# A change to a kernel

A Trainium2 kernel in Tile. Each change is traced through the code before it is run; then its result is given, and at the end why.

## The inputs

From the reference program:

~~~python
D_MODEL = 2048
BATCH = 1
SEQ = 256
DEPTH = 2
N_META = 16
MIX_WIDTH = D_MODEL
V_DIM = 128
QK_NOPE = 128
QK_ROPE = 64
QK_DIM = QK_NOPE + QK_ROPE
ATT_HEADS = (MIX_WIDTH // 2) // V_DIM
ATT_WIDTH = ATT_HEADS * V_DIM
Q_LORA = 512
KV_LORA = 256
HY_WIDTH = MIX_WIDTH - ATT_WIDTH
HY_ORDER = 2
SHORT_CONV = 3
FILT_EMB = 33
FILT_BANDS = (FILT_EMB - 1) // 2
FILT_ORDER = 64
DECAY_TARGET = 1e-2
FAST_DECAY_PCT = 0.3
SLOW_DECAY_PCT = 1.5
D_FF = -(-8 * D_MODEL // (3 * 256)) * 256
ROPE_THETA = 10000.0
Q_BLOCK = 128
EPS = 1e-6
IN_COLS = Q_LORA + KV_LORA + QK_ROPE + (HY_ORDER + 1) * HY_WIDTH
kernel_name = 'hybrid_mla_hyena_encoder'
_drawn_inputs = setup_inputs
def setup_inputs(seed: int = 0) -> dict:
    key = jax.random.key(seed)
    ks = jax.random.split(key, 32)
    def nrm(k, shape, scale):
        return jax.random.normal(k, shape, jnp.float32) * scale
    return {
        'x': nrm(ks[0], (BATCH, SEQ, D_MODEL), 1.0),
        'meta_tokens': nrm(ks[1], (N_META, D_MODEL), 1.0),
        'norm_mix_g': 1.0 + nrm(ks[2], (DEPTH, D_MODEL), 0.02),
        'w_in': nrm(ks[3], (DEPTH, D_MODEL, IN_COLS), D_MODEL ** -0.5),
        'q_lat_g': 1.0 + nrm(ks[4], (DEPTH, Q_LORA), 0.02),
        'kv_lat_g': 1.0 + nrm(ks[5], (DEPTH, KV_LORA), 0.02),
        'w_uq': nrm(ks[6], (DEPTH, Q_LORA, ATT_HEADS * QK_DIM), Q_LORA ** -0.5),
        'w_ukv': nrm(ks[7], (DEPTH, KV_LORA, ATT_HEADS * (QK_NOPE + V_DIM)), KV_LORA ** -0.5),
        'q_norm_g': 1.0 + nrm(ks[8], (DEPTH, QK_DIM), 0.02),
        'k_norm_g': 1.0 + nrm(ks[9], (DEPTH, QK_DIM), 0.02),
        'conv_w': nrm(ks[10], (DEPTH, SHORT_CONV, (HY_ORDER + 1) * HY_WIDTH), SHORT_CONV ** -0.5),
        'conv_b': nrm(ks[11], (DEPTH, (HY_ORDER + 1) * HY_WIDTH), 0.02),
        'filt_w1': nrm(ks[12], (DEPTH, FILT_EMB, FILT_ORDER), FILT_EMB ** -0.5),
        'filt_b1': nrm(ks[13], (DEPTH, FILT_ORDER), 0.1),
        'filt_freq1': 1.0 + nrm(ks[14], (DEPTH, FILT_ORDER), 0.1),
        'filt_w2': nrm(ks[15], (DEPTH, FILT_ORDER, FILT_ORDER), FILT_ORDER ** -0.5),
        'filt_b2': nrm(ks[16], (DEPTH, FILT_ORDER), 0.1),
        'filt_freq2': 1.0 + nrm(ks[17], (DEPTH, FILT_ORDER), 0.1),
        'filt_w3': nrm(ks[18], (DEPTH, FILT_ORDER, 2 * HY_WIDTH), FILT_ORDER ** -0.5),
        'hy_skip': nrm(ks[19], (DEPTH, HY_WIDTH), 1.0),
        'attn_out_g': 1.0 + nrm(ks[20], (DEPTH, ATT_WIDTH), 0.02),
        'hy_out_g': 1.0 + nrm(ks[21], (DEPTH, HY_WIDTH), 0.02),
        'w_out': nrm(ks[22], (DEPTH, MIX_WIDTH, D_MODEL), MIX_WIDTH ** -0.5),
        'norm_ffn_g': 1.0 + nrm(ks[23], (DEPTH, D_MODEL), 0.02),
        'w_gate': nrm(ks[24], (DEPTH, D_MODEL, D_FF), D_MODEL ** -0.5),
        'w_up': nrm(ks[25], (DEPTH, D_MODEL, D_FF), D_MODEL ** -0.5),
        'w_down': nrm(ks[26], (DEPTH, D_FF, D_MODEL), D_FF ** -0.5),
    }
def setup_inputs(seed=0):
    import zlib
    import numpy as np
    out = dict(_drawn_inputs(seed))
    spreads = {}
    factors = {'q_lat_g': 4.885,
     'q_norm_g': 5.168,
     'k_norm_g': 4.579,
     'attn_out_g': 3.438,
     'hy_out_g': 3.797,
     'norm_ffn_g': 3.564}
    for name, (base, spread) in spreads.items():
        noise = np.random.default_rng([zlib.crc32(name.encode()), seed]).standard_normal(out[name].shape)
        drawn = base * np.exp(spread * noise) if base else spread * noise
        out[name] = __import__('jax').numpy.asarray(drawn.astype(out[name].dtype))
    for name, factor in factors.items():
        out[name] = (out[name] * factor).astype(out[name].dtype)
    return out
~~~

## The kernel

This version passes the check below.

~~~python
import math
from contextlib import ExitStack
import concourse.bass as bass
import concourse.tile as tile
from concourse import mybir
from concourse.masks import make_identity
from concourse._compat import with_exitstack
F32 = mybir.dt.float32
F32R = mybir.dt.float32r
AF = mybir.ActivationFunctionType
ALU = mybir.AluOpType
AX = mybir.AxisListType
P = 128
T = 272
NM = 16
KT = 16
NL = 2
DFF_T = 44
FF_CHUNKS = ((0, 16), (16, 16), (32, 12))
HEADS = 8
EPS = 1e-6
SCALE = 192.0 ** -0.5
C_GM, C_GF, C_GQL, C_GKL = 0, 16, 32, 36
C_QN, C_QR, C_QRS, C_KN, C_KR, C_KRS = 38, 39, 40, 41, 42, 43
C_W0, C_W1, C_W2, C_CB = 44, 68, 92, 116
C_AG, C_HG = 140, 148
C_B1, C_F1, C_B2, C_F2 = 156, 157, 158, 159
C_T0 = 160
NP = 161
TS = 306
NR = 18
RAW_BUFS = 3
SPLIT_W = 512
SPLIT_BUFS = 6
HEAP = 112
GB = 3
CHAINS = ("dma", "hi", "lo")
PREP = 2
NEARLY = 2
QV = 3
SCHED = (
    dict(lat=1, nets=0, pair=(4, 4, 11, 11), tab=16, conv=(14, 15, 17, 18), gq=1, gp=2, gt=3, gl=1, gw=2, gm=1, gf=3, gk=2, gu=3, gy=2, uw=(1, 3), fe=1),
    dict(lat=0, nets=0, pair=(2, 6, 9, 11), tab=14, conv=(12, 17, 17, 22), gq=2, gp=2, gt=1, gl=1, gw=2, gm=1, gf=1, gk=2, gu=2, gy=2, uw=(1,), fe=1),
)
@with_exitstack
def tile_hybrid_encoder(ctx: ExitStack, tc: tile.TileContext, a: dict):
    nc = tc.nc
    PS = bass.MemoryType.PSUM
    cpool = ctx.enter_context(tc.tile_pool(name="cpool", bufs=1))
    heap = ctx.enter_context(tc.tile_pool(name="heap", bufs=HEAP))
    rawp = ctx.enter_context(tc.tile_pool(name="rawp", bufs=RAW_BUFS))
    hip = ctx.enter_context(tc.tile_pool(name="hip", bufs=SPLIT_BUFS))
    lop = ctx.enter_context(tc.tile_pool(name="lop", bufs=SPLIT_BUFS))
    smallp = ctx.enter_context(tc.tile_pool(name="smallp", bufs=24))
    remp = ctx.enter_context(tc.tile_pool(name="remp", bufs=4))
    psg = ctx.enter_context(tc.tile_pool(name="psg", bufs=GB, space=PS))
    psa = ctx.enter_context(tc.tile_pool(name="psa", bufs=8 - GB, space=PS))
    MM = nc.tensor.matmul
    TR = nc.tensor.transpose
    chains = {}
    def chain(key, bi):
        if key in CHAINS:
            if key in chains:
                tc.add_manual_dep(
                    bi.ins, chains[key],
                    mybir.DependencyInfo(mybir.DependencyClass.NoSync, mybir.DependencyReason.DATA),
                    reason="stream order")
            chains[key] = bi.ins.name
        return bi
    uid = [0]
    def nm(s):
        uid[0] += 1
        return f"{s}_{uid[0]}"
    def HT(name, dt=F32):
        return heap.tile([P, T], dt, tag="t1", name=nm(name))
    def SM(name):
        return smallp.tile([P, 1], F32, tag="s1", name=nm(name))
    def PG(name):
        return psg.tile([P, 512], F32, tag="g", name=nm(name))
    def PA(name):
        return psa.tile([P, 512], F32, tag="a", name=nm(name))
    ident = cpool.tile([P, P], F32, name="ident")
    make_identity(nc, ident)
    ones = cpool.tile([P, P], F32, name="ones")
    nc.gpsimd.memset(ones, 1.0)
    epsb = cpool.tile([P, 1], F32, name="epsb")
    nc.gpsimd.memset(epsb, EPS)
    par = cpool.tile([P, NL * NP], F32, name="par")
    nc.scalar.dma_start(out=par, in_=a["par"])
    cosT = cpool.tile([P, T], F32, name="cosT")
    sinT = cpool.tile([P, T], F32, name="sinT")
    def pc(l, c):
        return par[:, l * NP + c : l * NP + c + 1]
    hq = [cpool.tile([P, 4, T], F32, name=f"h{q}") for q in range(4)]
    h = [hq[m // 4][:, m % 4, :] for m in range(KT)]
    def split(hi, lo, src, g=None, chained=False, pool=False):
        if g is None:
            h_ = nc.scalar.copy(out=hi, in_=src)
            l_ = (nc.gpsimd if pool else nc.vector).tensor_tensor(
                out=lo, in0=src, in1=hi.bitcast(F32), op=ALU.subtract)
            if chained:
                chain("hi", h_)
                if not pool:
                    chain("lo", l_)
        else:
            nc.scalar.activation(hi, src, AF.Copy, scale=g)
            nc.vector.scalar_tensor_tensor(
                out=lo, in0=src, scalar=g, in1=hi.bitcast(F32), op0=ALU.mult, op1=ALU.subtract
            )
    def load(src, rows, width, name):
        t = HT(name)
        nc.sync.dma_start(out=t[:rows, :width], in_=src)
        return t
    def load_raw(src, ncols, name):
        raw = rawp.tile([P, 2048], F32, tag="raw", name=nm(name))
        chain("dma", nc.sync.dma_start(out=raw[:, :ncols], in_=src))
        return raw
    class Parts:
        def __init__(self, src, ncols, name, pool=()):
            self.tiles, self.name = [], name
            if src is None:
                return
            raw = load_raw(src, ncols, name)
            for c in range(0, ncols, SPLIT_W):
                self.more(raw, c, min(SPLIT_W, ncols - c), c // SPLIT_W in pool)
        def more(self, raw, c, w, pool=False):
            hi = hip.tile([P, SPLIT_W], F32R, tag="hi", name=nm(self.name + "h"))
            lo = lop.tile([P, SPLIT_W], F32R, tag="lo", name=nm(self.name + "l"))
            split(hi[:, :w], lo[:, :w], raw[:, c : c + w], chained=True, pool=pool)
            self.tiles.append((hi, lo))
        def at(self, c, n=P):
            hi, lo = self.tiles[c // SPLIT_W]
            o = c % SPLIT_W
            return hi[:, o : o + n], lo[:, o : o + n]
    def mm3(ps, lh, ll, rh, rl, first, last):
        MM(ps, lhsT=lh, rhs=rh, start=first, stop=False)
        MM(ps, lhsT=lh, rhs=rl, start=False, stop=False)
        MM(ps, lhsT=ll, rhs=rh, start=False, stop=last)
    def gemm_tile(ps, src, nk, xs, t0, name, pool=()):
        parts = Parts(src, nk * P, name, pool)
        for k in range(nk):
            wh, wl = parts.at(k * P)
            xh, xl = xs[k]
            mm3(ps[:, : T - t0], wh, wl, xh[:, t0:T], xl[:, t0:T], k == 0, k == nk - 1)
    def rstd(acc, n, t0, name, more=None):
        w = slice(t0, T)
        ps = PA(name + "s")
        MM(ps[:, : T - t0], lhsT=ones, rhs=acc[:, w], start=True, stop=more is None)
        if more is not None:
            MM(ps[:, : T - t0], lhsT=ones, rhs=more[:, w], start=False, stop=True)
        t = HT(name + "r")
        rsqrt(t, HT(name + "r0"), HT(name + "m"), ps[:, : T - t0], w, n)
        return t
    def rsqrt(t, r0, m, psw, w, n):
        nc.scalar.activation(t[:, w], psw, AF.Ln, bias=epsb[:, 0:1], scale=1.0 / n)
        nc.scalar.activation(r0[:, w], t[:, w], AF.Exp, scale=-0.5)
        nc.vector.tensor_scalar(out=m[:, w], in0=psw, scalar1=1.0 / n, scalar2=EPS,
                                op0=ALU.mult, op1=ALU.add)
        nc.scalar.activation(t[:, w], r0[:, w], AF.Square)
        nc.vector.scalar_tensor_tensor(out=t[:, w], in0=t[:, w], scalar=-0.5, in1=m[:, w],
                                       op0=ALU.mult, op1=ALU.mult)
        nc.vector.scalar_tensor_tensor(out=t[:, w], in0=t[:, w], scalar=1.5, in1=r0[:, w],
                                       op0=ALU.add, op1=ALU.mult)
    class Sum2:
        def __init__(self, name):
            self.acc = self.more = None
            self.name = name
        def add(self, src, t0=0, eng=None, pool_sq=False):
            w = slice(t0, T)
            sq = HT(self.name + "q")
            if pool_sq:
                nc.gpsimd.tensor_tensor(out=sq[:, w], in0=src, in1=src, op=ALU.mult)
            else:
                nc.scalar.activation(sq[:, w], src, AF.Square)
            if self.acc is None:
                self.acc = sq
            else:
                (eng or nc.gpsimd).tensor_tensor(out=self.acc[:, w], in0=self.acc[:, w], in1=sq[:, w], op=ALU.add)
    class Normed:
        def __init__(self, l, gcol, t0, name):
            self.l, self.gcol, self.t0, self.name = l, gcol, t0, name
            self.x = []
            self.sum = Sum2(name)
        def split(self, m):
            w = slice(self.t0, T)
            hi, lo = HT(self.name + "h", F32R), HT(self.name + "l", F32R)
            split(hi[:, w], lo[:, w], h[m][:, w], pc(self.l, self.gcol + m))
            self.x.append((hi, lo))
        def square(self, m):
            self.sum.add(h[m][:, self.t0 : T], self.t0)
        def add(self, m):
            self.split(m)
            self.square(m)
        def rstd(self):
            return rstd(self.sum.acc, 2048, self.t0, self.name, self.sum.more)
    TWO_PI = 2.0 * math.pi
    TP_HI = 6.28125
    TP_LO = TWO_PI - TP_HI
    MAGIC = 1.5 * 2.0 ** 23
    last_fn = [None]
    def ln_exp_tables():
        with tc.issue_after(last_fn[0].ins):
            nc.scalar.preload_act_table_set("natural_log_exp_and_others")
    fw = cpool.tile([64, NL * P], F32, name="fw")
    zT = cpool.tile([64, T], F32, name="zT")
    st = [[cpool.tile([P, TS], F32R, name=f"st{i}_{l}") for i in range(2)] for l in range(NL)]
    def sine(ps, l, cb, cf):
        x, k = HT("sx"), HT("sk")
        x, k = x[:64], k[:64]
        nc.vector.tensor_scalar(out=x, in0=ps, scalar1=pc(l, cb)[:64], scalar2=pc(l, cf)[:64],
                                op0=ALU.add, op1=ALU.mult)
        nc.vector.tensor_scalar(out=k, in0=x, scalar1=1.0 / TWO_PI, scalar2=MAGIC,
                                op0=ALU.mult, op1=ALU.add)
        nc.vector.tensor_scalar(out=k, in0=k, scalar1=MAGIC, scalar2=None, op0=ALU.subtract)
        nc.vector.scalar_tensor_tensor(out=x, in0=k, scalar=-TP_HI, in1=x, op0=ALU.mult, op1=ALU.add)
        nc.vector.scalar_tensor_tensor(out=x, in0=k, scalar=-TP_LO, in1=x, op0=ALU.mult, op1=ALU.add)
        nc.vector.tensor_scalar(out=x, in0=x, scalar1=3.1415925, scalar2=-3.1415925,
                                op0=ALU.min, op1=ALU.max)
        last_fn[0] = nc.scalar.activation(k, x, AF.Sin)
        return k
    def filter_nets():
        h1, h2 = [], []
        for l in range(NL):
            ps = PA("f1")
            MM(ps[:64, :T], lhsT=fw[:33, l * P : l * P + 64], rhs=zT[:33], start=True, stop=True)
            h1.append(sine(ps[:64, :T], l, C_B1, C_F1))
        yield
        for l in range(NL):
            ps = PA("f2")
            MM(ps[:64, :T], lhsT=fw[:64, l * P + 64 : (l + 1) * P], rhs=h1[l], start=True, stop=True)
            h2.append(sine(ps[:64, :T], l, C_B2, C_F2))
        ln_exp_tables()
        yield
        for l in range(NL):
            st1, st2 = st[l]
            nc.gpsimd.memset(st1.bitcast(F32), 0.0)
            nc.gpsimd.memset(st2.bitcast(F32), 0.0)
            for d, e, n in ((0, 0, 265), (265, 256, 9), (288, 265, 7), (297, 265, 7)):
                src, o = h2[l][:, e : e + n], slice(d, d + n)
                nc.scalar.copy(out=st1[:64, o], in_=src)
                nc.scalar.copy(out=st2[:64, o], in_=src)
                nc.vector.tensor_tensor(out=st1[64:, o], in0=src, in1=st1[:64, o].bitcast(F32), op=ALU.subtract)
        yield
    nx = Normed(0, C_GM, 0, "nm")
    pre = [PG("pre") for _ in range(3)]
    raws = [rawp.tile([P, 2048], F32, tag="raw", name=nm("first")) for _ in range(3)]
    for q in range(4):
        for m in ((0, 2), (2, 4)) if q == 0 else ((0, 4),):
            nc.sync.dma_start(out=hq[q][:, m[0] : m[1], :], in_=a["xT"][:, 4 * q + m[0] : 4 * q + m[1], :])
            if m[0] == 0:
                for b in range(3):
                    nc.sync.dma_start(out=raws[b][:, 512 * q : 512 * (q + 1)],
                                      in_=a["w_in"][0, b][:, 512 * q : 512 * (q + 1)])
    nc.scalar.preload_act_table_set("natural_log_exp_and_others")
    parts = [Parts(None, 0, "pre") for _ in range(3)]
    odd = Sum2("nm")
    for q in range(4):
        for m in range(4 * q, 4 * q + 4):
            nx.split(m)
        for b in range(3):
            parts[b].more(raws[b], 512 * q, 512, b == PREP)
        for m in range(4 * q, 4 * q + 4):
            if m % 2:
                odd.add(h[m], 0, nc.gpsimd, True)
            else:
                nx.sum.add(h[m], 0, nc.vector)
        for k in range(4 * q, 4 * q + 4):
            for b in range(3):
                wh, wl = parts[b].at(k * P)
                mm3(pre[b][:, :T], wh, wl, nx.x[k][0], nx.x[k][1], k == 0, k == KT - 1)
    nx.sum.more = odd.acc
    nc.scalar.dma_start(out=fw, in_=a["fw"])
    nc.scalar.dma_start(out=zT[:33], in_=a["zT"])
    nc.scalar.dma_start(out=cosT, in_=a["cosT"])
    nc.scalar.dma_start(out=sinT, in_=a["sinT"])
    CH = ((0, 128), (128, 240), (240, 272))
    def drive(fill, threads):
        live, todo = [], sorted(threads, key=lambda x: x[0])
        i = 0
        done = False
        while not done or live or todo:
            if not done:
                done = next(fill, "end") == "end"
            while todo and (todo[0][0] <= i or done):
                live.append(todo.pop(0)[1])
            live = [t for t in live if next(t, "end") != "end"]
            i += 1
    for l in range(NL):
        last = l == NL - 1
        sched = SCHED[l]
        def gap(key):
            for _ in range(sched[key]):
                yield
        q0 = NM if last else 0
        w = slice(q0, T)
        NT = T - q0
        qch = ((16, 144), (144, 272)) if last else ((16, 144), (144, 272), (0, 16))
        r1 = nx.rstd()
        xs = nx.x
        def w_in(b, t0, name):
            if l == 0 and b < 3:
                return pre[b]
            ps = (PA if l == 0 and b < 7 else PG)(name)
            gemm_tile(ps, a["w_in"][l, b], KT, xs, t0, name, sched["uw"] if name == "u" else ())
            return ps
        def latent(b0, n, t0, name, raws=None, s=None, pss=None):
            w = slice(t0, T)
            raws = [] if raws is None else raws
            s = s or Sum2(name)
            for i in range(n):
                ps = pss[i] if pss else w_in(b0 + i, t0, name)
                c = HT(name + "c")
                nc.vector.tensor_tensor(out=c[:, w], in0=ps[:, : T - t0], in1=r1[:, w], op=ALU.mult)
                s.add(c[:, w], t0)
                raws.append(c)
            return raws, s
        def latent_norm(raws, s, t0, gcol, width, name):
            w = slice(t0, T)
            r = rstd(s.acc, width, t0, name)
            out = []
            for i, c in enumerate(raws):
                nc.vector.scalar_tensor_tensor(out=c[:, w], in0=c[:, w], scalar=pc(l, gcol + i),
                                               in1=r[:, w], op0=ALU.mult, op1=ALU.mult)
                hi, lo = HT(name + "h", F32R), HT(name + "l", F32R)
                split(hi[:, w], lo[:, w], c[:, w])
                out.append((hi, lo))
            return out
        SW = ((0, 32), (32, 0), (64, 96), (96, 64))
        def rope_tables(cg, cgs):
            cg_, sg_ = HT("cg"), HT("sg")
            nc.gpsimd.tensor_scalar(out=cg_, in0=cosT, scalar1=pc(l, cg), scalar2=None, op0=ALU.mult)
            nc.gpsimd.tensor_scalar(out=sg_, in0=sinT, scalar1=pc(l, cgs), scalar2=None, op0=ALU.mult)
            return cg_, sg_
        def rope(src, tabs, t0):
            w = slice(t0, T)
            xsw, o = HT("rs"), HT("ro")
            for d, s in SW:
                nc.scalar.copy(out=xsw[d : d + 32, w], in_=src[s : s + 32])
            nc.vector.tensor_tensor(out=o[:, w], in0=src, in1=tabs[0][:, w], op=ALU.mult)
            nc.gpsimd.tensor_tensor(out=xsw[:, w], in0=xsw[:, w], in1=tabs[1][:, w], op=ALU.mult)
            nc.gpsimd.tensor_tensor(out=o[:, w], in0=o[:, w], in1=xsw[:, w], op=ALU.add)
            return o
        at = {}
        amix = [None] * HEADS
        sum_a = Sum2("sa")
        vs = [[None] * 4 for _ in CH]
        qps = [w_in(3 + i, q0, "ql") for i in range(NEARLY)] if l == 0 else []
        kvc, kvs = latent(0, 2, 0, "kv")
        kr = HT("kr")
        ps = w_in(2, 0, "kr")
        kvl = latent_norm(kvc, kvs, 0, C_GKL, 256, "kv")
        nc.vector.tensor_tensor(out=kr, in0=ps[:, :T], in1=r1, op=ALU.mult)
        qlc, qls = [], Sum2("ql")
        if qps:
            latent(3, NEARLY, q0, "ql", qlc, qls, qps)
        latent(3 + len(qps), QV - len(qps), q0, "ql", qlc, qls)
        parts = Parts(a["w_v"][l], 2048, "wv")
        for c, (c0, c1) in enumerate(CH):
            n = c1 - c0
            for half in range(2):
                ps = PA("v")
                for k in range(2):
                    wh, wl = parts.at(k * 1024 + half * 512, 512)
                    lh, ll = kvl[k][0][:, c0:c1], kvl[k][1][:, c0:c1]
                    MM(ps[:n], lhsT=lh, rhs=wh, start=k == 0, stop=False)
                    MM(ps[:n], lhsT=lh, rhs=wl, start=False, stop=False)
                    MM(ps[:n], lhsT=ll, rhs=wh, start=False, stop=k == 1)
                for j in range(2):
                    src = ps[:n, j * 256 : (j + 1) * 256]
                    hi = HT("vh", F32R)
                    nc.scalar.copy(out=hi[:n, :256], in_=src)
                    if c == 2:
                        nc.scalar.copy(out=hi[n : 2 * n, :256], in_=src)
                        lo = hi[2 * n : 3 * n]
                    else:
                        lo = HT("vl", F32R)
                    nc.vector.tensor_tensor(out=lo[:n, :256], in0=src, in1=hi[:n, :256].bitcast(F32), op=ALU.subtract)
                    vs[c][2 * half + j] = (hi, lo)
        latent(3 + QV, 4 - QV, q0, "ql", qlc, qls)
        def latents():
            at["qla"] = latent_norm(qlc, qls, q0, C_GQL, 512, "ql")
            ktab = rope_tables(C_KR, C_KRS)
            at["qtab"] = rope_tables(C_QR, C_QRS)
            krot = rope(kr, ktab, 0)
            khi, klo = HT("krh", F32R), HT("krl", F32R)
            split(khi, klo, krot)
            at["krot"] = (khi, klo)
            at["krsq"] = HT("krsq")
            nc.scalar.activation(at["krsq"], kr, AF.Square)
            yield
        def softmax(ps, n, rk, rq, name):
            mx, sm = SM("mx"), SM("sm")
            p = HT(name)
            nc.vector.tensor_tensor(out=p[:n], in0=ps[:n, :T], in1=rk[:n], op=ALU.mult)
            nc.vector.tensor_reduce(out=mx[:n], in_=p[:n], axis=AX.X, op=ALU.max)
            nc.vector.tensor_scalar(out=mx[:n], in0=mx[:n], scalar1=rq[1][:n], scalar2=None, op0=ALU.mult)
            nc.scalar.activation(p[:n], p[:n], AF.Exp, bias=mx[:n], scale=rq[0][:n], accum_out=sm[:n])
            nc.vector.reciprocal(out=sm[:n], in_=sm[:n])
            nc.vector.tensor_scalar(out=p[:n], in0=p[:n], scalar1=sm[:n], scalar2=None, op0=ALU.mult)
            return p
        def pair(pr):
            parts = Parts(a["w_qk"][l, pr], 2048, "wq")
            pst = []
            qla = at["qla"]
            for i in range(3):
                ps = PA("q")
                for k in range(4):
                    wh, wl = parts.at((i * 4 + k) * P)
                    mm3(ps[:, :NT], wh, wl, qla[k][0][:, w], qla[k][1][:, w], k == 0, k == 3)
                pst.append(ps[:, :NT])
            qrsq = HT("qrsq")
            def head_evict(ps, gcol, sqr, half, t0, name):
                w = slice(t0, T)
                hi, lo, sq = HT(name + "h", F32R), HT(name + "l", F32R), HT(name + "s")
                nc.scalar.activation(sq[:, w], ps, AF.Square)
                split(hi[:, w], lo[:, w], ps, pc(l, gcol))
                hs = slice(64 * half, 64 * half + 64)
                nc.gpsimd.tensor_tensor(out=sq[hs, w], in0=sq[hs, w], in1=sqr[hs, w], op=ALU.add)
                return hi, lo, sq
            nc.scalar.activation(qrsq[:, w], pst[2], AF.Square)
            qrot = rope(pst[2], at["qtab"], q0)
            qe = [head_evict(pst[j], C_QN, qrsq, j, q0, "qn") for j in range(2)]
            qr = []
            for j in range(2):
                hs = slice(64 * j, 64 * j + 64)
                oh = slice(64 - 64 * j, 128 - 64 * j)
                t = HT("qr", F32R)
                nc.scalar.copy(out=t[hs, w], in_=qrot[hs, w])
                nc.vector.tensor_tensor(out=t[oh, w], in0=qrot[hs, w], in1=t[hs, w].bitcast(F32), op=ALU.subtract)
                qr.append(t)
            ke = []
            for j in range(2):
                ps = PA("k")
                for k in range(2):
                    wh, wl = parts.at(1536 + (j * 2 + k) * P)
                    mm3(ps[:, :T], wh, wl, kvl[k][0], kvl[k][1], k == 0, k == 1)
                ke.append(head_evict(ps[:, :T], C_KN, at["krsq"], j, 0, "kn"))
            yield from gap("gq")
            nq = len(qch)
            rk = [rstd(ke[j][2], 192, 0, "kn") for j in range(2)]
            ps = PA("qn")
            for j in range(2):
                for c, (s0, s1) in enumerate(qch):
                    o = j * nq + c
                    s1 = max(s1, s0 + P)
                    MM(ps[:, o : o + 1], lhsT=qe[j][2][:, s0:s1], rhs=ones[:, :1], start=True, stop=True)
            rq, rqn = HT("rq"), HT("rqn")
            rsqrt(rq, HT("rqt"), HT("rqm"), ps[:, : 2 * nq], slice(0, 2 * nq), 192)
            nc.vector.tensor_scalar(out=rqn[:, : 2 * nq], in0=rq[:, : 2 * nq], scalar1=-SCALE, scalar2=None, op0=ALU.mult)
            nc.vector.tensor_scalar(out=rq[:, : 2 * nq], in0=rq[:, : 2 * nq], scalar1=SCALE, scalar2=None, op0=ALU.mult)
            yield from gap("gp")
            def scores(j):
                ps_ = []
                kh, kl = ke[j][:2]
                qh, ql = qe[j][:2]
                for c, (s0, s1) in enumerate(qch):
                    n = s1 - s0
                    o = j * nq + c
                    ps = PA("s")
                    pw = ps[:n, :T]
                    MM(pw, lhsT=qr[j][:, s0:s1], rhs=at["krot"][0], start=True, stop=False)
                    MM(pw, lhsT=qr[j][:, s0:s1], rhs=at["krot"][1], start=False, stop=False)
                    mm3(pw, qh[:, s0:s1], ql[:, s0:s1], kh, kl, False, True)
                    ps_.append(softmax(ps, n, rk[j], (rq[:, o : o + 1], rqn[:, o : o + 1]), "p"))
                return ps_
            def turn(p):
                pt = []
                for c, (c0, c1) in enumerate(CH):
                    n = c1 - c0
                    pp = PA("pt")
                    for (s0, s1), x in zip(qch, p):
                        TR(out=pp[:n, s0:s1], in_=x[: s1 - s0, c0:c1], identity=ident[: s1 - s0, : s1 - s0])
                    hi = HT("pth", F32R)
                    nc.scalar.copy(out=hi[:n, w], in_=pp[:n, w])
                    if c == 2:
                        nc.scalar.copy(out=hi[2 * n : 3 * n, w], in_=pp[:n, w])
                        lo = hi[n : 2 * n]
                    else:
                        lo = HT("ptl", F32R)
                    nc.vector.tensor_tensor(out=lo[:n, w], in0=pp[:n, w], in1=hi[:n, w].bitcast(F32), op=ALU.subtract)
                    pt.append((hi, lo))
                return pt
            def outp(j, pt):
                hd = 2 * pr + j
                po = PA("o")
                o = slice(j * P, (j + 1) * P)
                for c, (c0, c1) in enumerate(CH[:2]):
                    n = c1 - c0
                    mm3(po[:, :NT], vs[c][pr][0][:n, o], vs[c][pr][1][:n, o], pt[c][0][:n, w], pt[c][1][:n, w],
                        c == 0, False)
                MM(po[:, :NT], lhsT=vs[2][pr][0][:96, o], rhs=pt[2][0][:96, w], start=False, stop=True)
                hi, lo = HT("mh", F32R), HT("ml", F32R)
                sum_a.add(po[:, :NT], q0)
                split(hi[:, w], lo[:, w], po[:, :NT], pc(l, C_AG + hd))
                amix[hd] = (hi, lo)
            p0 = scores(0)
            yield
            t0_ = turn(p0)
            p1 = scores(1)
            yield
            outp(0, t0_)
            t1_ = turn(p1)
            yield
            outp(1, t1_)
            yield
        x0s = [None] * 8
        vvs = [None] * 8
        def stream_tile(j, b, t0):
            ps = w_in(b, t0, "u")
            w = slice(t0, T)
            u, c = HT("u"), HT("uc")
            nc.vector.tensor_tensor(out=u[:, w], in0=ps[:, : T - t0], in1=r1[:, w], op=ALU.mult)
            nc.scalar.activation(c[:, w], u[:, w], AF.Identity, scale=pc(l, C_W1 + j), bias=pc(l, C_CB + j))
            nc.vector.scalar_tensor_tensor(out=c[:, t0 + 1 : T], in0=u[:, t0 : T - 1], scalar=pc(l, C_W0 + j),
                                           in1=c[:, t0 + 1 : T], op0=ALU.mult, op1=ALU.add)
            nc.vector.scalar_tensor_tensor(out=c[:, t0 : T - 1], in0=u[:, t0 + 1 : T], scalar=pc(l, C_W2 + j),
                                           in1=c[:, t0 : T - 1], op0=ALU.mult, op1=ALU.add)
            return c
        def hyena_in():
            for i in range(8):
                x1 = stream_tile(8 + i, 7 + 2 * i, 0)
                yield
                v = stream_tile(16 + i, 8 + 2 * i, 0)
                nc.gpsimd.tensor_tensor(out=v, in0=v, in1=x1, op=ALU.mult)
                vvs[i] = v
                yield
            for i in range(8):
                x0s[i] = stream_tile(i, 23 + i, q0 - 2 if q0 else 0)
                yield
        sum_y = Sum2("sy")
        ymix = [None] * 8
        ft = {}
        def conv_tables():
            W = (256, 256, 256, 128)
            def loads(src, rows, widths, name):
                out, c = [], 0
                for wd in widths:
                    out.append((load(src[:rows, c : c + wd], rows, wd, name), wd))
                    c += wd
                return out
            def table(raws, name):
                out = []
                for raw, wd in raws:
                    hi, lo = HT(name + "h", F32R), HT(name + "l", F32R)
                    split(hi[:, :wd], lo[:, :wd], raw[:, :wd])
                    out.append((hi, lo))
                return out
            def rem_table(raws):
                out = []
                for raw, wd in raws:
                    t = HT("fr", F32R)
                    nc.scalar.copy(out=t[:96, :wd], in_=raw[:96, :wd])
                    nc.vector.tensor_tensor(out=t[64:96, :wd], in0=raw[64:96, :wd],
                                            in1=t[64:96, :wd].bitcast(F32), op=ALU.subtract)
                    out.append(t)
                return out
            r0 = loads(a["dft"], P, (256,) * 5, "ftw")
            yield from gap("gt")
            r1_ = loads(a["rdft"], 96, W, "frw")
            ft["main"] = table(r0, "ft")
            yield from gap("gt")
            r0 = loads(a["idft"], P, (T,) * 5, "itw")
            ft["rem"] = rem_table(r1_)
            yield from gap("gt")
            ft["inv"] = table(r0, "it")
            yield
        FT = {"R0": (((0, 0, 0),), (0, 0)), "R1": (((0, P, 1),), (0, P)),
              "I0": (((1, 0, 1),), (1, 0)), "I1": (((1, P, 0),), (1, P)),
              "PU": (((2, 0, 0), (2, P, 1)), (2, 0)),
              "PA": (((3, 0, 0), (3, P, 1)), (2, P)),
              "PB": (((4, 0, 0), (4, P, 1)), (3, 0))}
        def dft(ps, name, sig, first=True, last_=True):
            main, rem = sig
            blocks, (ri, ro) = FT[name]
            for x, (i, o, c) in enumerate(blocks):
                th, tl = ft["main"][i]
                sh, sl = main[c]
                mm3(ps, th[:, o : o + P], tl[:, o : o + P], sh[:, :256], sl[:, :256],
                    first and x == 0, False)
            MM(ps, lhsT=ft["rem"][ri][:96, ro : ro + P], rhs=rem[:96, :256], start=False, stop=last_)
        def rem_tile(name):
            t = HT(name, F32R)
            nc.gpsimd.memset(t.bitcast(F32)[:96, :256], 0.0)
            return t
        def rem_split(t, src, cs):
            nc.scalar.copy(out=t[0:NR, cs], in_=src)
            nc.scalar.copy(out=t[64 : 64 + NR, cs], in_=src)
            nc.vector.tensor_tensor(out=t[32 : 32 + NR, cs], in0=src, in1=t[0:NR, cs].bitcast(F32), op=ALU.subtract)
        def conv_group(g):
            st1, st2 = st[l]
            c0 = (g % 2) * 512
            wf, wb = (load(a["w3"][l, g // 2][:, c0 + d * 256 : c0 + (d + 1) * 256], P, 256, "w3") for d in range(2))
            dec = [load(a["dec"][g, c], P, 256, "dec") for c in range(2)]
            dec.append(load(a["dec"][g, 2][:50], 50, 256, "dec"))
            skip = load(a["skip"][l, g], NR, 256, "skip")
            yield from gap("gl")
            def parts_of(t, name):
                hi, lo = HT(name + "h", F32R), HT(name + "l", F32R)
                split(hi[:, :256], lo[:, :256], t[:, :256])
                return hi, lo
            w3 = []
            for op, x, y in ((ALU.add, wf, wb), (ALU.subtract, wb, wf)):
                t = HT("w3s")
                nc.gpsimd.tensor_tensor(out=t[:, :256], in0=x[:, :256], in1=y[:, :256], op=op)
                w3.append(t)
            yield from gap("gw")
            w3 = [parts_of(t, "w3") for t in w3]
            yield from gap("gm")
            def filt(c0, n):
                ps = PA("h")
                for x, (hi, lo) in enumerate(w3):
                    o = ps[:n, x * 256 : (x + 1) * 256]
                    MM(o, lhsT=st1[:, c0 : c0 + n], rhs=hi[:, :256], start=True, stop=False)
                    MM(o, lhsT=st2[:, c0 : c0 + n], rhs=lo[:, :256], start=False, stop=True)
                return ps
            fs = ([], [])
            for c in range(2):
                ps = filt(c * P, P)
                for x in range(2):
                    t = HT("fb")
                    nc.vector.tensor_tensor(out=t[:, :256], in0=ps[:, x * 256 : (x + 1) * 256],
                                            in1=dec[c][:, :256], op=ALU.mult)
                    fs[x].append(t)
            ps = filt(256, 50)
            q0_, q1_ = slice(0, NR), slice(32, 32 + NR)
            rs = []
            for x in range(2):
                t, u = HT("rt"), HT("ru")
                px = ps[:, x * 256 : (x + 1) * 256]
                nc.vector.tensor_tensor(out=t[q0_, :256], in0=px[q0_], in1=dec[2][q0_, :256], op=ALU.mult)
                if x == 0:
                    nc.vector.scalar_tensor_tensor(out=t[q0_, :256], in0=ps[q0_, 256:512], scalar=pc(l, C_T0)[q0_],
                                                   in1=t[q0_, :256], op0=ALU.mult, op1=ALU.add)
                    nc.gpsimd.tensor_tensor(out=t[q0_, :256], in0=t[q0_, :256], in1=skip[q0_, :256], op=ALU.add)
                nc.vector.tensor_tensor(out=u[q0_, :256], in0=px[q1_], in1=dec[2][q1_, :256], op=ALU.mult)
                nc.gpsimd.tensor_tensor(out=t[q0_, :256], in0=t[q0_, :256], in1=u[q0_, :256], op=ALU.add)
                rs.append(t)
            am, bm = [], []
            for lst, (d, r) in zip((am, bm), fs):
                for op in (ALU.add, ALU.subtract):
                    t = HT("av")
                    (nc.gpsimd if op == ALU.add else (nc.gpsimd if sched["fe"] else nc.vector)).tensor_tensor(out=t[:, :256], in0=d[:, :256], in1=r[:, :256], op=op)
                    lst.append(t)
            yield from gap("gf")
            am, bm = ([parts_of(t, "k") for t in x] for x in (am, bm))
            arem, brem = rem_tile("ar"), rem_tile("br")
            rem_split(arem, rs[0][q0_, :256], slice(0, 256))
            rem_split(brem, rs[1][q0_, :256], slice(0, 256))
            folded = []
            for i in range(2):
                vv = vvs[2 * g + i]
                f, r = HT("vf"), remp.tile([P, NR], F32, tag="r1", name=nm("vr"))
                for x, op in enumerate((ALU.add, ALU.subtract)):
                    nc.gpsimd.tensor_tensor(out=f[:, x * P : (x + 1) * P], in0=vv[:, 1 : P + 1],
                                            in1=vv[:, T - 1 : 143 : -1], op=op)
                    nc.gpsimd.tensor_tensor(out=r[:, 9 * x : 9 * x + 7], in0=vv[:, 129:136],
                                            in1=vv[:, 143:136:-1], op=op)
                    nc.gpsimd.tensor_copy(out=r[:, 9 * x + 7 : 9 * x + 9], in_=vv[:, 136::-136])
                folded.append((f, r))
            yield from gap("gk")
            A, B = (am, arem), (bm, brem)
            ker = {}
            for names in (("R0", "I0"), ("R1", "I1"), ("P",)):
                ps = PA("K" + names[0])
                for x, name in enumerate(names):
                    o = ps[:, x * 256 : (x + 1) * 256]
                    if name == "P":
                        dft(o, "PA", A, True, False)
                        dft(o, "PB", B, False, True)
                    else:
                        dft(o, name, B if x else A)
                for x, name in enumerate(names):
                    t = HT("K" + name)
                    nc.scalar.copy(out=t[:, :256], in_=ps[:, x * 256 : (x + 1) * 256])
                    ker[name] = t
            um = [(HT("uh", F32R), HT("ul", F32R)) for _ in range(2)]
            urem = rem_tile("ur")
            for i in range(2):
                f, r = folded[i]
                pp = PA("vt")
                for c in range(2):
                    TR(out=pp[:, c * P : (c + 1) * P], in_=f[:, c * P : (c + 1) * P], identity=ident)
                TR(out=pp[:NR, 2 * P : 3 * P], in_=r, identity=ident)
                cs = slice(i * P, (i + 1) * P)
                sg = [(um[c][0][:, cs], um[c][1][:, cs], pp[:, c * P : (c + 1) * P]) for c in range(2)]
                sg.append((urem[0:NR, cs], urem[32 : 32 + NR, cs], pp[:NR, 2 * P : 3 * P]))
                for hi, lo, src in sg:
                    nc.scalar.copy(out=hi, in_=src)
                nc.scalar.copy(out=urem[64 : 64 + NR, cs], in_=sg[2][2])
                for hi, lo, src in sg:
                    nc.vector.tensor_tensor(out=lo, in0=src, in1=hi.bitcast(F32), op=ALU.subtract)
            U = (um, urem)
            yield from gap("gu")
            ys = []
            def ysplit(y):
                hi, lo = HT("yh", F32R), HT("yl", F32R)
                split(hi[:, :256], lo[:, :256], y[:, :256])
                ys.append((hi, lo))
            for j in range(2):
                pu = PA("Ur")
                pr_, pi_ = pu[:, :256], pu[:, 256:]
                dft(pr_, f"R{j}", U)
                dft(pi_, f"I{j}", U)
                kre, kim = ker[f"R{j}"], ker[f"I{j}"]
                t = [HT("yp") for _ in range(4)]
                for tt, u_, k_ in ((t[0], pr_, kre), (t[1], pi_, kim), (t[2], pi_, kre), (t[3], pr_, kim)):
                    nc.vector.tensor_tensor(out=tt[:, :256], in0=u_[:, :256], in1=k_[:, :256], op=ALU.mult)
                nc.gpsimd.tensor_tensor(out=t[0][:, :256], in0=t[0][:, :256], in1=t[1][:, :256], op=ALU.add)
                nc.gpsimd.tensor_tensor(out=t[2][:, :256], in0=t[2][:, :256], in1=t[3][:, :256], op=ALU.subtract)
                ysplit(t[0])
                ysplit(t[2])
            pu = PA("Up")
            dft(pu[:, :256], "PU", U)
            t = HT("yp")
            nc.vector.tensor_tensor(out=t[:, :256], in0=pu[:, :256], in1=ker["P"][:, :256], op=ALU.mult)
            ysplit(t)
            yield from gap("gy")
            for i in range(2):
                m = 2 * g + i
                cs = slice(i * P, (i + 1) * P)
                po = PA("cv")
                for s in range(5):
                    it = ft["inv"][s]
                    mm3(po[:, :NT], ys[s][0][:, cs], ys[s][1][:, cs], it[0][:, w], it[1][:, w], s == 0, s == 4)
                y = HT("y")
                nc.vector.tensor_tensor(out=y[:, w], in0=po[:, :NT], in1=x0s[m][:, w], op=ALU.mult)
                sum_y.add(y[:, w], q0)
                hi, lo = HT("mh", F32R), HT("ml", F32R)
                split(hi[:, w], lo[:, w], y[:, w], pc(l, C_HG + m))
                ymix[m] = (hi, lo)
            yield
        def add_res(m, ps, r):
            psw = ps[:, :NT]
            nc.vector.tensor_tensor(out=psw, in0=psw, in1=r[:, w], op=ALU.mult)
            nc.vector.tensor_tensor(out=h[m][:, w], in0=h[m][:, w], in1=psw, op=ALU.add)
        def fill():
            yield from hyena_in()
            r_a = rstd(sum_a.acc, 1024, q0, "ra")
            for m in range(KT):
                ps = PG("wo")
                gemm_tile(ps, a["w_out"][l, 0, m], 8, amix, q0, "wo")
                add_res(m, ps, r_a)
                yield
        threads = [(sched["lat"], latents())] + [(t0, pair(p)) for p, t0 in enumerate(sched["pair"])]
        if not last:
            threads.append((sched["nets"], filter_nets()))
        threads.append((sched["tab"], conv_tables()))
        threads += [(t0, conv_group(g)) for g, t0 in enumerate(sched["conv"])]
        drive(fill(), threads)
        r_y = rstd(sum_y.acc, 1024, q0, "ry")
        nf = Normed(l, C_GF, q0, "nf")
        for m in range(KT):
            ps = (PA if m % 2 else PG)("wo")
            gemm_tile(ps, a["w_out"][l, 1, m], 8, ymix, q0, "wo")
            add_res(m, ps, r_y)
            nf.add(m)
        r2 = nf.rstd()
        xf = nf.x
        acts = {}
        def gate_up(c):
            f0, fn = FF_CHUNKS[c]
            for f in range(f0, f0 + fn):
                pg = PG("fg")
                gemm_tile(pg, a["w_gate"][l, f], KT, xf, q0, "wg")
                pu = PG("fu")
                gemm_tile(pu, a["w_up"][l, f], KT, xf, q0, "wu")
                t, u = HT("gt"), HT("up")
                nc.vector.tensor_tensor(out=t[:, w], in0=pg[:, :NT], in1=r2[:, w], op=ALU.mult)
                last_fn[0] = nc.scalar.activation(t[:, w], t[:, w], AF.Silu)
                nc.vector.tensor_tensor(out=u[:, w], in0=pu[:, :NT], in1=r2[:, w], op=ALU.mult)
                nc.gpsimd.tensor_tensor(out=t[:, w], in0=t[:, w], in1=u[:, w], op=ALU.mult)
                hi, lo = HT("ah", F32R), HT("al", F32R)
                split(hi[:, w], lo[:, w], t[:, w])
                acts[f] = (hi, lo)
        nx = None if last else Normed(l + 1, C_GM, 0, "nm")
        def down(c, final):
            f0, fn = FF_CHUNKS[c]
            for m in range(KT):
                ps = PG("fd")
                gemm_tile(ps, a["w_down"][l, m][:, f0 * P : (f0 + fn) * P], fn,
                          [acts[f] for f in range(f0, f0 + fn)], q0, "wd")
                nc.vector.tensor_tensor(out=h[m][:, w], in0=h[m][:, w], in1=ps[:, :NT], op=ALU.add)
                if final:
                    if last:
                        nc.sync.dma_start(out=a["out"][m], in_=h[m][:, w])
                    else:
                        nx.add(m)
        nch = len(FF_CHUNKS)
        gate_up(0)
        for c in range(1, nch):
            gate_up(c)
            down(c - 1, False)
        if not last:
            ln_exp_tables()
        down(nch - 1, True)
def host_layout(inp):
    import numpy as np
    f = np.float32
    g = {k: np.asarray(v) for k, v in inp.items()}
    o = {}
    h0 = np.concatenate([g["meta_tokens"], g["x"][0]], axis=0)
    o["xT"] = np.ascontiguousarray(h0.T.reshape(KT, P, T).transpose(1, 0, 2))
    def blocks(w, nk):
        k, m = w.shape
        return np.ascontiguousarray(
            w.reshape(nk, P, m // P, P).transpose(2, 1, 0, 3).reshape(m // P, P, nk * P))
    hy = 832
    cols = [np.arange(512, 640), np.arange(640, 768), np.tile(np.arange(768, 832), 2)]
    cols += [np.arange(i * P, (i + 1) * P) for i in range(4)]
    for i in range(8):
        cols.append(hy + 1024 + i * P + np.arange(P))
        cols.append(hy + 2048 + i * P + np.arange(P))
    for i in range(8):
        cols.append(hy + i * P + np.arange(P))
    cols = np.concatenate(cols)
    o["w_in"] = np.stack([blocks(g["w_in"][l][:, cols], KT) for l in range(NL)])
    wq, wv = [], []
    for l in range(NL):
        prs = []
        kv = g["w_ukv"][l].reshape(256, HEADS, 256)
        for pr in range(4):
            h0_, h1_ = 2 * pr * 192, (2 * pr + 1) * 192
            c = np.concatenate([h0_ + np.arange(128), h1_ + np.arange(128),
                                h0_ + 128 + np.arange(64), h1_ + 128 + np.arange(64)])
            b = blocks(g["w_uq"][l][:, c], 4)
            kb = blocks(np.ascontiguousarray(kv[:, 2 * pr : 2 * pr + 2, :128]).reshape(256, 256), 2)
            prs.append(np.concatenate([b.transpose(1, 0, 2).reshape(P, 1536),
                                       kb.transpose(1, 0, 2).reshape(P, 512)], axis=1))
        wq.append(np.stack(prs))
        v = np.ascontiguousarray(kv[:, :, 128:]).reshape(2, P, 1024)
        wv.append(v.transpose(1, 0, 2).reshape(P, 2048))
    o["w_qk"], o["w_v"] = (np.ascontiguousarray(np.stack(x)) for x in (wq, wv))
    o["w_out"] = np.stack([np.stack([blocks(g["w_out"][l][:1024], 8), blocks(g["w_out"][l][1024:], 8)])
                           for l in range(NL)])
    o["w_gate"] = np.stack([blocks(g["w_gate"][l], KT) for l in range(NL)])
    o["w_up"] = np.stack([blocks(g["w_up"][l], KT) for l in range(NL)])
    o["w_down"] = np.stack([blocks(g["w_down"][l], DFF_T) for l in range(NL)])
    par = np.zeros((P, NL, NP), f)
    fw = np.zeros((64, NL, P), f)
    w3 = np.zeros((NL, 2, P, 1024), f)
    for l in range(NL):
        q = par[:, l]
        def put(c, v):
            v = v.reshape(-1, P).T
            q[:, c : c + v.shape[1]] = v
        def dup(v):
            return np.tile(v, 2)
        put(C_GM, g["norm_mix_g"][l])
        put(C_GF, g["norm_ffn_g"][l])
        put(C_GQL, g["q_lat_g"][l])
        put(C_GKL, g["kv_lat_g"][l])
        for nme, cn, cr, cs in (("q_norm_g", C_QN, C_QR, C_QRS), ("k_norm_g", C_KN, C_KR, C_KRS)):
            v = g[nme][l]
            put(cn, v[:128])
            put(cr, dup(v[128:]))
            put(cs, dup(np.roll(v[128:], 32)))
        for i, c in enumerate((C_W0, C_W1, C_W2)):
            put(c, g["conv_w"][l, i])
        put(C_CB, g["conv_b"][l])
        put(C_AG, g["attn_out_g"][l])
        put(C_HG, g["hy_out_g"][l])
        put(C_B1, dup(g["filt_b1"][l]))
        put(C_F1, dup(g["filt_freq1"][l]))
        put(C_B2, dup(g["filt_b2"][l]))
        put(C_F2, dup(g["filt_freq2"][l]))
        fw[:33, l, :64] = g["filt_w1"][l]
        fw[:, l, 64:] = g["filt_w2"][l]
        w = g["filt_w3"][l].reshape(64, 2, 4, 256).transpose(2, 0, 1, 3).reshape(2, 2, 64, 512)
        w = w.transpose(0, 2, 1, 3).reshape(2, 64, 1024)
        w3[l, :, :64] = w
        w3[l, :, 64:] = w
        q[[8, 17], C_T0] = -0.5
    o["par"] = par.reshape(P, NL * NP)
    o["fw"] = fw.reshape(64, NL * P)
    o["w3"] = w3
    skip = np.zeros((NL, 4, NR, 256), f)
    skip[:, :, 8] = skip[:, :, 17] = g["hy_skip"].reshape(NL, 4, 256)
    o["skip"] = skip
    pos = np.arange(T, dtype=f)
    inv = (f(10000.0) ** (-np.arange(0, 64, 2, dtype=f) / f(64))).astype(f)
    ang = pos[:, None] * inv[None, :]
    ang = np.concatenate([ang, ang], axis=1)
    sgn = np.concatenate([-np.ones(32, f), np.ones(32, f)])
    o["cosT"] = np.ascontiguousarray(np.tile(np.cos(ang).T, (2, 1))).astype(f)
    o["sinT"] = np.ascontiguousarray(np.tile((np.sin(ang) * sgn).T, (2, 1))).astype(f)
    t = np.linspace(0.0, 1.0, T, dtype=f)[:, None]
    wpos = (f(2.0 * math.pi) * np.arange(T, dtype=f) / f(T)).astype(f)
    freqs = np.linspace(1e-4, 15, 16, dtype=f)
    za = wpos[:, None] * freqs[None, :]
    up, rem, back = np.arange(1, 129), np.r_[129:137, 0], np.arange(143, 136, -1)
    down = T - up
    z = np.concatenate([t, np.cos(za), -np.sin(za)], axis=1).T
    o["zT"] = np.ascontiguousarray(z[:, np.r_[up, down, rem, back]]).astype(f)
    deltas = np.abs(np.linspace(math.log(1e-2) / 1.5, math.log(1e-2) / 0.3, 1024, dtype=f))
    decay = np.exp(-t * deltas[None, :]).astype(f)
    dec = np.zeros((3, P, 1024), f)
    dec[0], dec[1] = decay[up], decay[down]
    dec[2, 0:9] = dec[2, 9:18] = decay[rem]
    dec[2, [8, 17]] *= f(0.5)
    dec[2, 32:39], dec[2, 41:48] = decay[back], -decay[back]
    o["dec"] = np.ascontiguousarray(dec.reshape(3, P, 4, 256).transpose(2, 0, 1, 3))
    n = 2 * T
    tt = np.arange(T)[:, None]
    fr = np.arange(T + 1)[None, :]
    an = 2 * np.pi * ((tt * fr) % n) / n
    C, S = np.cos(an), np.sin(an)
    S[:, 0] = 0.0
    S[:, T] = 0.0
    ev, od = np.arange(0, 256, 2), np.arange(1, 256, 2)
    even = np.arange(256, T + 1) % 2 == 0
    def blocks_of(rows):
        c, s_ = C[rows], S[rows]
        z = np.zeros((len(rows), P))
        top = [[c[:, ev], z], [z, c[:, od]], [z, s_[:, ev]], [s_[:, od], z]]
        c, s_ = c[:, 256:], s_[:, 256:]
        for lay in ("RIIR", "RR  ", "  II"):
            pair = []
            for d in range(2):
                b = np.zeros((len(rows), P))
                for x, kind in enumerate(lay):
                    if kind == "R":
                        b[:, 32 * x : 32 * x + 17] = c * (even if d == 0 else ~even)
                    elif kind == "I":
                        b[:, 32 * x : 32 * x + 17] = s_ * (~even if d == 0 else even)
                pair.append(b)
            top.append(pair)
        return top
    m = blocks_of(up)
    o["dft"] = np.concatenate([m[0][0], m[1][1], m[2][1], m[3][0]] + [x for p in m[4:] for x in p],
                              axis=1).astype(f)
    m = blocks_of(rem)
    rd = np.zeros((P, 7 * P), f)
    for x, (bs, bd) in enumerate(m):
        bd[7] = 0.0
        for off in (0, 32, 64):
            rd[off : off + 9, x * P : (x + 1) * P] = bs
            rd[off + 9 : off + 18, x * P : (x + 1) * P] = bd
    o["rdft"] = rd
    cf = np.full(T + 1, 2.0)
    cf[0] = cf[T] = 1.0
    WC = (C * cf / n).T
    WS = (S * cf / n).T
    idft = np.zeros((P, 5, T), f)
    for j, fs in enumerate((ev, od)):
        idft[:, 2 * j] = WC[fs]
        idft[:, 2 * j + 1] = WS[fs]
    for off, src in ((0, WC), (32, WS), (64, WC), (96, -WS)):
        idft[off : off + 17, 4] = src[256:]
    o["idft"] = idft.reshape(P, 5 * T)
    return o
def kernel(**inputs):
    import numpy as _np
    import concourse.bacc as _bacc
    import concourse.tile as _tile
    from concourse import mybir as _mybir
    from concourse.bass_utils import run_bass_kernel_spmd as _run
    arrays = host_layout(inputs)
    nc = _bacc.Bacc("TRN2", target_bir_lowering=False, num_devices=1)
    aps = {}
    for name, arr in arrays.items():
        aps[name] = nc.dram_tensor(name, arr.shape, _mybir.dt.from_np(arr.dtype), kind="ExternalInput").ap()
    aps["out"] = nc.dram_tensor("out", (KT, P, 256), _mybir.dt.float32, kind="ExternalOutput").ap()
    with _tile.TileContext(nc, schedule_with_timeline_sim=True) as tc:
        tile_hybrid_encoder(tc, aps)
    r = _run(nc, [arrays], core_ids=[0])
    y = _np.asarray(r.results[0]["out"])
    return _np.ascontiguousarray(y.reshape(2048, 256).T)[None]
~~~

## The check

Each version is built for the chip and then run in the instruction-level simulator with its race detector on. The run must end, and the outputs must be finite and agree with the reference within bounds. A version can fail by a data race, a semaphore race, a deadlock, NaN or inf, wrong values, a read of memory that it has not written, or a refusal by the build. The simulator fills memory that was never written with NaN and refuses most reads of bytes that still belong to an earlier tile. Tile gives a tile its slot at its first write; tiles of one tag take their slots in the order in which the code first writes them, while other ready work may be reordered; a deadlock over slots is found when the kernel is built.

## Change 1, to the kernel above

~~~diff
--- before.py
+++ after.py
@@ -16,7 +16,7 @@
 KT = 16
 NL = 2
 DFF_T = 44
-FF_CHUNKS = ((0, 16), (16, 16), (32, 12))
+FF_CHUNKS = ((0, 11), (11, 11), (22, 11), (33, 11))
 HEADS = 8
 EPS = 1e-6
 SCALE = 192.0 ** -0.5
@@ -32,7 +32,7 @@
 RAW_BUFS = 3
 SPLIT_W = 512
 SPLIT_BUFS = 6
-HEAP = 112
+HEAP = 104
 GB = 3
 CHAINS = ("dma", "hi", "lo")
 PREP = 2
~~~

### Trace

1. Hunk one: `FF_CHUNKS` becomes four chunks of 11. It touches `acts`, the `w_down` slices, and the number of `down` passes. Hunk two: `HEAP` goes from 112 to 104, so tag "t1" has 104 slots of [P, 272].

2. Do the chunks still cover 44 blocks? 0–10, 11–21, 22–32, 33–43. `Parts` receives 11·128 = 1408 columns and splits them 512, 512, 384; block 10 sits at column 1280, inside the third part. `nch = len(FF_CHUNKS)` drives the loops, `down(2, False)` runs inside, and `down(3, True)` is final. The arithmetic only regroups adds into `h`. Heap in the FFN: `xf` 32 + two chunks 44 + `r2` 1 + a few temporaries, about 83. This closes.

3. The mixer does not shrink. Layer 0 base after `latents()`: `xs` 32, `r1` 1, `kvl` 4, `vs` 8+8+4 = 20, `qla` 8, `qtab` 2, `krot` 2, `krsq` 1, total 70. After its first step a pair holds 14 (`qe` 6, `qr` 2, `ke` 6).
At i=7: 70 + 3 `vvs` + 1 x1 + 28 = 102; `u` and `c` make 104. It fits exactly.

4. Layer 0, i=21: `xs`+`r1` 33, `vvs` 8, `x0s` 5, `amix`+acc 17, groups 6, 6, 8, 6, tables 14 = 103. `u` and `c` need 105. Does this deadlock? The remaining projections x0[6] and x0[7] need only `PG` slots (three) and split buffers, so PE can run them ahead, and `xs` frees 32. Program-order excess alone is therefore no deadlock; the question is what can release without a new heap tile. Later layer 0 peaks, without `xs`, stay near 99.

5. Layer 1 timing: pairs start at 2, 6, 9, 11; tables at 14 with `gt=1` (main 15, remainder 16, inverse 17); groups at 12, 17, 17, 22.
At i=10, 103 + 2 overflows, but pair 1's score matmuls into `PA` free five operands. At i=13, 103 + 2 overflows, but `outp(1)` of pair 1 frees its `pt` 5 and `vs` 5. Both clear.

6. i=17: after `ft["inv"]`, 102 are live; groups 1 and 2 load six tiles each. Pair 3's `outp(1)` matmuls can go ahead, freeing 10, so the loads end at exactly 104. At i=18, x0[2]'s `u` needs a slot. Group 0's kernel transforms (R0/I0, R1/I1, P) take three `PA` slots beside pair 3's `po`; their matmuls free `am`, `bm`, `arem`, `brem`, 10 tiles. This clears too.

7. i=19, after x0[3]: `xs`+`r1` 33, `vvs` 6 (group 0 folded two), `x0s` 4, `amix` 16, `sum_a.acc` 1, tables 10+4+10 = 24, groups 1 and 2 six each (`dec` 3, `skip` 1, w3 sums 2). Total 96, before group 0's new tiles and with its folded tiles already transposed and freed.
Group 0 then writes `ker` 5, `urem` 1, and `um` hi 2: 104. The next writes, `nc.vector.tensor_tensor(out=lo, in0=src, in1=hi.bitcast(F32), op=ALU.subtract)`, first touch the two `um` lo tiles, the 105th and 106th.

8. Can anything free a slot here?
- `xs`: x0[4], x0[5], x0[6] can fill the three `PG` banks, but x0[7] needs a fourth; a bank frees only once a new `u` is written, and that heap tile comes after `um` lo.
- `ker`: its readers write new "yp" tiles.
- `um` hi and `urem`: `dft(pr_, "R0", U)` needs the missing lo.
- `vvs`: `folded` writes new "vf" tiles.
- Groups 1 and 2: `parts_of` writes new tiles, and `filt` needs those.
- `amix`: the "wo" gemms come after x0[7] in `PG` order.
- `sum_a.acc`: its `PA` tile follows blocked ones; even freed, it gives one slot and two are needed.
- `ft`, `x0s`: readers lie beyond the blocked transforms.

9. Does the same count agree with 112? At i=19 the peak is 106. At i=20, x0[4] gives 107, then `parts_of` of groups 1 and 2 peaks at 112 exactly. At i=21 the last two projections fit in `PG` and release `xs`. The old constant is consistent with the count.

10. The chunk change is sound, but it relieves only the FFN. The layer 1 mixer needs 106 slots where nothing else can retire, against 104. The wait on `um` lo is circular and should be found at build time. The remaining doubt is a two-tile margin in the hand count. The forecast is a slot deadlock.

Verdict before the run: it deadlocks (chance of passing: 12 in 100).

### Result

The version deadlocked.

~~~text
DeadlockException: Deadlock detected!
Tile vr_4249_20969 (needed by I-20971, InstTensorTensor from kernel.py::656) is waiting for a slot of tag 'r1' of pool 'remp' (bufs=4); all of that tag's slots are held by vr_4070_20259, vr_4072_20267, vr_4084_20301, vr_4086_20309.
Tile ul_3957_19816 (needed by I-19829, InstTensorTensor from kernel.py::691) is waiting for a slot of tag 't1' of pool 'heap' (bufs=104); all of that tag's slots are held by KI0_3950_19783, KI1_3953_19796, KP_3955_19813, KR0_3949_19781, KR1_3952_19794, dec_3906_19583, dec_3907_19585, dec_3908_19587, dec_3912_19595, dec_3913_19597, dec_3914_19599, fr_3852_19396, fr_3853_19399, fr_3854_19402, fr_3855_19405, fth_3790_19184, fth_3792_19188, fth_3794_19192, fth_3796_19196, fth_3798_19200, ftl_3791_19185, ftl_3793_19189, ftl_3795_19193, ftl_3797_19197, ftl_3799_19201, ith_3894_19559, ith_3896_19563, [cut]
Tile u_4093_20328 (needed by I-20347, InstMatmult from kernel.py::136) is waiting for a slot of tag 'g' of pool 'psg' (bufs=3); all of that tag's slots are held by u_3963_19843, u_3983_19932, u_4047_20159.
Tile woh_4159_20647 (needed by I-20649, InstTensorCopy from kernel.py::98) is waiting for a slot of tag 'hi' of pool 'hip' (bufs=6); all of that tag's slots are held by uh_4095_20331, uh
  line 963, in kernel: with _tile.TileContext(nc, schedule_with_timeline_sim=True) as tc:
~~~

## Trying a fix

Steps 7 and 8 found this fault. `ul_3957_19816` is the first `um` lo of group 0, held by 104 slots that include `ker` and six `dec` tiles of groups 1 and 2; `u_4093_20328` is x0[7] without a `PG` bank. The `HEAP` line set it off; the holder list is cut.

~~~diff
--- before.py
+++ after.py
@@ -41,5 +41,5 @@
 SCHED = (
     dict(lat=1, nets=0, pair=(4, 4, 11, 11), tab=16, conv=(14, 15, 17, 18), gq=1, gp=2, gt=3, gl=1, gw=2, gm=1, gf=3, gk=2, gu=3, gy=2, uw=(1, 3), fe=1),
-    dict(lat=0, nets=0, pair=(2, 6, 9, 11), tab=14, conv=(12, 17, 17, 22), gq=2, gp=2, gt=1, gl=1, gw=2, gm=1, gf=1, gk=2, gu=2, gy=2, uw=(1,), fe=1),
+    dict(lat=0, nets=0, pair=(2, 6, 9, 11), tab=14, conv=(12, 24, 24, 29), gq=2, gp=2, gt=1, gl=1, gw=2, gm=1, gf=1, gk=2, gu=2, gy=2, uw=(1,), fe=1),
 )
 @with_exitstack
~~~

Groups 1 and 2 now load at i=24, after x0[7], so the 12 tiles they held at i=19 are absent: 84 + 10 = 94. Group 0's product stage then peaks near 103 of 104, with x0[6] and x0[7] able to run ahead and free `xs`. Later, without `xs`, the peak is lower. Spacing between groups 1, 2 and 3 stays five steps, so four `remp` slots still serve. The tight hand count is the main risk. Chance of passing: 86 in 100.

The patched version passed the check.

The pass confirms that layer 1 builds with 104 slots once groups 1 and 2 start at i=24; the patched version was not run on a chip. The patch cures the fault and keeps both changed lines. It gives up the overlap of those groups with x0[2] to x0[7], and puts group 3 seven steps later. The pass does not prove the peak of 103: it is a hand count.

## Why change 1 failed

Rule, from the settled slot rule: a tile gets its slot at its first write, in code order within its tag. A wait for a slot is circular when every holder still has a use that cannot run before the waiting tile, or a later tile of that tag, is written. The use may need that tile directly, or through a slot of another tag such as a PSUM bank.

Before the change, 112 slots covered the 106 of i=19, so x0[4]'s `u` could empty a bank, x0[7]'s matmuls could run, and `xs` could retire.

On a chip. The build stops while the instructions are being ordered, so no program exists and nothing reaches a chip.

The trace in hindsight. The forecast was right, by the right cause. Steps 7 and 8 decided it, and the message agrees with both.

The recounts of 103 (i=10, i=13, with group 0's six loads at 13), 102 (i=17) and 106 (i=19) hold. Step 9's 112 at i=20 also recounts, but only as a program-order peak: it is no proof that 112 slots are required, because x0[7] can run ahead and release `xs` once a bank empties.

Step 10's doubt over a two-tile margin is settled by the deadlock. The patched version passes with `HEAP = 104` and all four chunks of 11, so neither the chunks nor layer 0 stood in the way; the fault lay in what layer 1 kept alive at once.

To carry over. When a shared slot count is cut on the strength of one phase that shrinks, count the live tiles of that tag in every other phase. Where the count exceeds the slots, check whether ready work, such as matmuls into free PSUM banks, can still retire tiles without a new slot of that tag.
